# A change to a kernel

A Trainium2 kernel in Tile. Each change is traced through the code before it is run; then its result is given, and at the end why.

## The inputs

From the reference program:

~~~python
D_MODEL = 1024
BATCH = 1
SEQ = 512
DEPTH = 1
CHUNK = 64
MIX_WIDTH = D_MODEL
CONV_W = MIX_WIDTH // 2
LRU_W = MIX_WIDTH - CONV_W
N_CONV_HEADS = 8
N_LRU_HEADS = 8
CONV_HD = CONV_W // N_CONV_HEADS
LRU_HD = LRU_W // N_LRU_HEADS
SHORT_CONV_K = 3
LRU_CONV_K = 4
LRU_C = 8.0
N_IN = 3 * CONV_W + 2 * LRU_W
PEER_HEADS = 8
PEER_TOPK = 16
N_KEYS = 128
N_EXPERTS = N_KEYS * N_KEYS
PEER_DK = 128
PEER_DK_HALF = PEER_DK // 2
PEER_BLOCK = 128
EPS = 1e-6
kernel_name = "hybrid_conv_rglru_peer_adaln_block"
_drawn_inputs = setup_inputs
def setup_inputs(seed: int = 0) -> dict:
    key = jax.random.key(seed)
    ks = jax.random.split(key, 24)
    f32 = jnp.float32
    L = DEPTH
    def nrm(k, shape, scale):
        return jax.random.normal(k, shape, f32) * scale
    a8 = jax.random.uniform(ks[13], (L, N_LRU_HEADS, LRU_HD), f32, 0.9, 0.999)
    a_base = a8 ** (1.0 / LRU_C)
    lru_lambda = jnp.log(a_base) - jnp.log1p(-a_base)
    return {
        "x": nrm(ks[0], (BATCH, SEQ, D_MODEL), 1.0),
        "c": nrm(ks[1], (BATCH, D_MODEL), 1.0),
        "w_ada": nrm(ks[2], (L, D_MODEL, 6 * D_MODEL), 0.5 * D_MODEL ** -0.5),
        "b_ada": nrm(ks[3], (L, 6 * D_MODEL), 0.02),
        "norm1_g": 1.0 + nrm(ks[4], (L, D_MODEL), 0.02),
        "w_in": nrm(ks[5], (L, D_MODEL, N_IN), D_MODEL ** -0.5),
        "conv_a_w": nrm(ks[6], (L, SHORT_CONV_K, CONV_W), SHORT_CONV_K ** -0.5),
        "conv_b_w": nrm(ks[7], (L, LRU_CONV_K, LRU_W), LRU_CONV_K ** -0.5),
        "conv_b_b": nrm(ks[8], (L, LRU_W), 0.02),
        "w_r": nrm(ks[9], (L, N_LRU_HEADS, LRU_HD, LRU_HD), LRU_HD ** -0.5),
        "b_r": nrm(ks[10], (L, N_LRU_HEADS, LRU_HD), 0.02),
        "w_i": nrm(ks[11], (L, N_LRU_HEADS, LRU_HD, LRU_HD), LRU_HD ** -0.5),
        "b_i": nrm(ks[12], (L, N_LRU_HEADS, LRU_HD), 0.02),
        "lru_lambda": lru_lambda,
        "gn_a": 1.0 + nrm(ks[14], (L, CONV_W), 0.02),
        "gn_b": 1.0 + nrm(ks[15], (L, LRU_W), 0.02),
        "w_out": nrm(ks[16], (L, MIX_WIDTH, D_MODEL), MIX_WIDTH ** -0.5),
        "norm2_g": 1.0 + nrm(ks[17], (L, D_MODEL), 0.02),
        "w_q": nrm(ks[18], (L, D_MODEL, PEER_HEADS * PEER_DK), D_MODEL ** -0.5),
        "sub_keys": nrm(ks[19], (L, PEER_HEADS, 2, N_KEYS, PEER_DK_HALF), PEER_DK_HALF ** -0.5),
        "expert_u": nrm(ks[20], (L, N_EXPERTS, D_MODEL), D_MODEL ** -0.5),
        "expert_v": nrm(ks[21], (L, N_EXPERTS, D_MODEL), PEER_HEADS ** -0.5),
        "final_g": 1.0 + nrm(ks[22], (D_MODEL,), 0.02),
    }
def setup_inputs(seed=0):
    import zlib
    import numpy as np
    out = dict(_drawn_inputs(seed))
    spreads = {}
    factors = {'norm1_g': 5.495,
     'conv_b_b': 3.281,
     'b_r': 53.912,
     'b_i': 48.931,
     'gn_a': 22.112,
     'gn_b': 53.321,
     'norm2_g': 29.417,
     'final_g': 22.299}
    for name, (base, spread) in spreads.items():
        noise = np.random.default_rng([zlib.crc32(name.encode()), seed]).standard_normal(out[name].shape)
        drawn = base * np.exp(spread * noise) if base else spread * noise
        out[name] = __import__('jax').numpy.asarray(drawn.astype(out[name].dtype))
    for name, factor in factors.items():
        out[name] = (out[name] * factor).astype(out[name].dtype)
    return out
~~~

## The kernel

This version passes the check below.

~~~python
from contextlib import ExitStack
import concourse.bass as bass
import concourse.tile as tile
from concourse import mybir
from concourse._compat import with_exitstack
F32 = mybir.dt.float32
FR = mybir.dt.float32r
F16 = mybir.dt.float16
I32 = mybir.dt.int32
U32 = mybir.dt.uint32
AF = mybir.ActivationFunctionType
OP = mybir.AluOpType
AX = mybir.AxisListType
T = 512
D = 1024
KB = 8
NT = 4
NE = 128
EPS = 1e-6
SMALL = {}
_off = 0
for _n, _w in (("c", 8), ("b_ada", 48), ("n1g", 8), ("n2g", 8), ("caw", 12), ("cbw", 16), ("cbb", 4),
               ("br", 4), ("bi", 4), ("lam", 4), ("gna", 4), ("gnb", 4)):
    SMALL[_n] = (_off, _w)
    _off += _w
NSMALL = _off
@with_exitstack
def block_kernel(ctx, tc, xT, small, w_ada, b_ada, w_in, w_r, w_i, w_out, w_q, keys, uT, u, v, final_g, out, dbg=None):
    nc = tc.nc
    dbg = dbg or {}
    PS = bass.MemoryType.PSUM
    const = ctx.enter_context(tc.tile_pool(name="const", bufs=1))
    persist = ctx.enter_context(tc.tile_pool(name="persist", bufs=1))
    wring = ctx.enter_context(tc.tile_pool(name="wring", bufs=2))
    dram = ctx.enter_context(tc.tile_pool(name="dram", bufs=1, space=bass.MemoryType.DRAM))
    def sm(name, lo=0, n=None):
        o, w = SMALL[name]
        return small_sb[:, o + lo:o + lo + (w if n is None else n)]
    small_sb = const.tile([128, NSMALL], F32, name="small_sb")
    nc.sync.dma_start(small_sb, small)
    ii = const.tile([128, 128], I32, name="ii")
    nc.gpsimd.iota(ii, pattern=[[1, 128]], base=0, channel_multiplier=-1)
    ident = const.tile([128, 128], F32, name="ident")
    nc.vector.tensor_scalar(ident, ii, 0.0, None, op0=OP.is_equal)
    iota = const.tile([128, 128], F32, name="iota")
    nc.gpsimd.iota(iota, pattern=[[1, 128]], base=0, channel_multiplier=0, allow_small_or_imprecise_dtypes=True)
    ones = const.tile([128, 1], F32, name="ones")
    nc.vector.memset(ones, 1.0)
    hind = const.tile([128, 2], F32, name="hind")
    nc.vector.memset(hind, 0.0)
    for s in range(2):
        nc.vector.memset(hind[64 * s:64 * s + 64, s:s + 1], 1.0)
    h2h = persist.tile([128, KB, T], FR, name="h2h")
    h2l = persist.tile([128, KB, T], FR, name="h2l")
    def load_w(src):
        raw = wring.tile([128, KB, 128], F32, name="wraw", bufs=3)
        nc.sync.dma_start(raw, src)
        return raw
    def split_w(raw):
        hi = wring.tile([128, KB, 128], FR, name="whi")
        lo = wring.tile([128, KB, 128], FR, name="wlo")
        nc.scalar.activation(hi, raw, AF.Copy)
        nc.vector.tensor_sub(lo, raw, hi.bitcast(F32))
        return hi, lo
    def mm3(ps, hi, lo, xh, xl, ks, first, last):
        for k in ks:
            nc.tensor.matmul(ps, hi[:, k, :], xh(k), start=first and k == ks[0], stop=False)
            nc.tensor.matmul(ps, hi[:, k, :], xl(k), start=False, stop=False)
            nc.tensor.matmul(ps, lo[:, k, :], xh(k), start=False, stop=last and k == ks[-1])
    pro = ExitStack()
    pers2 = pro.enter_context(tc.tile_pool(name="pers2", bufs=1))
    xs = pers2.tile([128, KB, T], F32, name="xs")
    nc.sync.dma_start(xs, xT.rearrange("(k p) t -> p k t", p=128))
    keys_sb = pers2.tile([128, 8, 128], F32, name="keys_sb")
    psA = pro.enter_context(tc.tile_pool(name="psA", bufs=1, space=PS))
    psZ = pro.enter_context(tc.tile_pool(name="psZ", bufs=1, space=PS))
    sq_pool = pro.enter_context(tc.tile_pool(name="sq", bufs=2))
    mx = ExitStack()
    mixp = mx.enter_context(tc.tile_pool(name="mixp", bufs=1))
    ybuf_h = mixp.tile([128, KB, T], FR, name="ybuf_h")
    ybuf_l = mixp.tile([128, KB, T], FR, name="ybuf_l")
    bd = mixp.tile([128, 2, 4, 128], F32, name="bd")
    nc.vector.memset(bd, 0.0)
    adac = const.tile([128, 48], F32, name="adac")
    tiny = const.tile([128, 4, 16], F32, name="tiny")
    def rsqrt_small(dst, src, scale, n):
        m = const.tile([128, 64], F32, name="rs_m")[:, :n]
        t = const.tile([128, 64], F32, name="rs_t")[:, :n]
        nc.vector.tensor_scalar(m, src, scale, EPS, op0=OP.mult, op1=OP.add)
        nc.scalar.activation(t, m, AF.Sqrt)
        nc.vector.reciprocal(dst, t)
        nc.vector.tensor_mul(t, dst, dst)
        nc.vector.tensor_mul(t, t, m)
        nc.vector.tensor_scalar(t, t, -0.5, 1.5, op0=OP.mult, op1=OP.add)
        nc.vector.tensor_mul(dst, dst, t)
    grow = None
    adx = ExitStack()
    ada_pool = adx.enter_context(tc.tile_pool(name="ada", bufs=3, side="right"))
    if True:
        def ada_group(g):
            pr = psA.tile([128, T], F32, name="ps_row")
            nc.vector.memset(pr, 0.0)
            for k in range(KB):
                wt = ada_pool.tile([128, 2048], F32, name="wada")
                nc.sync.dma_start(wt, w_ada[k * 128:(k + 1) * 128, g * 2048:(g + 1) * 2048])
                for b in range(4):
                    nc.tensor.matmul(pr[32 * b:32 * b + 1, :], cs[:, k:k + 1], wt[:, b * 512:(b + 1) * 512],
                                     start=(k == 0), stop=(k == KB - 1), skip_group_check=True)
            row = ada_pool.tile([128, T], F32, name="row", bufs=2)
            nc.scalar.activation(row, pr, AF.Copy)
            pc = psA.tile([128, 4, 128], F32, name="ps_row")
            for j in range(4):
                nc.tensor.transpose(pc[:, j, :], row[:, j * 128:(j + 1) * 128], ident)
            o = SMALL["b_ada"][0] + g * 16
            nc.vector.tensor_add(adac[:, g * 16:(g + 1) * 16].rearrange("p (b j) -> p b j", b=4),
                                 pc.rearrange("p j (b r) -> p b j r", r=32)[:, :, :, 0],
                                 small_sb[:, o:o + 16].rearrange("p (b j) -> p b j", b=4))
            return row
        cs = const.tile([128, KB], F32, name="cs")
        nc.scalar.activation(cs, sm("c"), AF.Silu)
        pst = psA.tile([128, NT], F32, name="ps_col")
        def stat(src, k, first, last):
            for t in range(NT):
                nc.tensor.matmul(pst[:, t:t + 1], src[:, t * 128:(t + 1) * 128], ones,
                                 start=first and t == 0, stop=last and t == NT - 1, skip_group_check=True)
        def rows_of(ps, rstd):
            for t in range(NT):
                nc.tensor.matmul(ps[:, t * 128:(t + 1) * 128], rstd[:, t:t + 1].to_broadcast([128, 128]), ident,
                                 start=True, stop=True)
        for k in range(KB):
            sq = sq_pool.tile([128, T], F32, name="sq")
            nc.scalar.activation(sq, xs[:, k, :], AF.Square)
            stat(sq, k, k == 0, k == KB - 1)
        rstd1 = const.tile([128, NT], F32, name="rstd1")
        rsqrt_small(rstd1, pst, 1.0 / D, NT)
        psr = psA.tile([128, T], F32, name="ps_rs")
        rows_of(psr, rstd1)
        ada_group(0)
        for s in range(2):
            for w, wsrc in enumerate((w_r, w_i)):
                nc.sync.dma_start(bd[64 * s:64 * s + 64, w, :, 64 * s:64 * s + 64],
                                  wsrc[s::2].rearrange("h i j -> i h j"))
        sp = const.tile([128, 4], F32, name="sp")
        l4 = const.tile([128, 8, 4], F32, name="l4")
        lam = sm("lam")
        z_, tn, e_, w_, w2, ac = (l4[:, i, :] for i in range(6))
        nc.vector.tensor_scalar(z_, lam, -1.0, None, op0=OP.mult)
        nc.vector.tensor_tensor(z_, z_, lam, op=OP.max)
        nc.scalar.activation(tn, z_, AF.Tanh, scale=1.0 / 16)
        nc.vector.tensor_scalar(e_, tn, 1.0, None, op0=OP.add)
        nc.vector.reciprocal(e_, e_)
        nc.vector.tensor_scalar(tn, tn, -1.0, 1.0, op0=OP.mult, op1=OP.add)
        nc.vector.tensor_mul(e_, e_, tn)
        for _ in range(3):
            nc.vector.tensor_mul(e_, e_, e_)
        nc.vector.tensor_scalar(w_, e_, 2.0, None, op0=OP.add)
        nc.vector.reciprocal(w_, w_)
        nc.vector.tensor_mul(w_, w_, e_)
        nc.vector.tensor_mul(w2, w_, w_)
        nc.vector.memset(ac, 1.0 / 15)
        for n in range(6, -1, -1):
            nc.vector.tensor_mul(ac, ac, w2)
            nc.vector.tensor_scalar(ac, ac, 1.0 / (2 * n + 1), None, op0=OP.add)
        nc.vector.tensor_mul(ac, ac, w_)
        nc.vector.tensor_scalar(z_, lam, -1.0, 0.0, op0=OP.mult, op1=OP.max)
        nc.vector.tensor_scalar(ac, ac, 8.0, None, op0=OP.mult)
        nc.vector.scalar_tensor_tensor(sp, z_, 4.0, ac, op0=OP.mult, op1=OP.add)
        A1 = const.tile([128, KB], F32, name="A1")
        nc.vector.scalar_tensor_tensor(A1, adac[:, 8:16], 1.0, sm("n1g"), op0=OP.add, op1=OP.mult)
        h1h, h1l = h2h, h2l
        def modulate(ps, k, A, B, hh, hl, full=None):
            t1 = sq_pool.tile([128, T], F32, name="mt1")
            nc.vector.tensor_mul(t1, xs[:, k, :], ps)
            f = sq_pool.tile([128, T], F32, name="mfull")
            nc.scalar.activation(f, t1, AF.Identity, scale=A[:, k:k + 1], bias=B[:, k:k + 1])
            nc.scalar.activation(hh[:, k, :], f, AF.Copy)
            nc.vector.tensor_sub(hl[:, k, :], f, hh[:, k, :].bitcast(F32))
            if full is not None:
                full(k, f)
        for k in range(KB):
            modulate(psr, k, A1, adac[:, 0:8], h1h, h1l)
    g2d = dram.tile([2, 512], F32, name="g2d")
    def ada_rest():
        ada_group(1)
        yield
        grow = ada_group(2)
        for b in range(2):
            nc.sync.dma_start(g2d[b:b + 1, :], grow[32 * (2 + b):32 * (2 + b) + 1, :])
        nc.sync.dma_start(keys_sb, keys)
        yield
    ada_it = ada_rest()
    mix = mx.enter_context(tc.tile_pool(name="mix", bufs=1))
    hx = lambda k: h1h[:, k, :]
    lx = lambda k: h1l[:, k, :]
    order = []
    for cb in range(4):
        order += [12 + cb, 16 + cb]
    for cb in range(4):
        order += [4 + cb, 8 + cb, cb]
    raws = {}
    def zblock(n, name):
        i = order.index(n)
        for j in range(i, min(i + 3, len(order))):
            if order[j] not in raws:
                raws[order[j]] = load_w(w_in[order[j]])
        hi, lo = split_w(raws[n])
        ps = psZ.tile([128, T], F32, name=name, bufs=3)
        mm3(ps, hi, lo, hx, lx, range(KB), True, True)
        return ps
    def head_norm(y, yoff, gname):
        ph = psA.tile([128, NT, 4, 2], F32, name="ps_col")
        for cb in range(4):
            sq = sq_pool.tile([128, T], F32, name="sq")
            nc.scalar.activation(sq, y[:, cb, :], AF.Square)
            for t in range(NT):
                nc.tensor.matmul(ph[:, t, cb, :], sq[:, t * 128:(t + 1) * 128], hind, start=True, stop=True)
        rs = const.tile([128, 32], F32, name="rs_h")
        rsqrt_small(rs, ph.rearrange("p a b c -> p (a b c)"), 1.0 / 64, 32)
        rsv = rs.rearrange("p (a b c) -> p a b c", a=NT, b=4)
        for cb in range(4):
            pr = psA.tile([128, T], F32, name="ps_row")
            for t in range(NT):
                for s in range(2):
                    nc.tensor.matmul(pr[64 * s:64 * s + 64, t * 128:(t + 1) * 128],
                                     rsv[:, t, cb, s:s + 1].to_broadcast([128, 64]), ident, start=True, stop=True)
            yn = sq_pool.tile([128, T], F32, name="mfull")
            nc.vector.scalar_tensor_tensor(yn, y[:, cb, :], sm(gname, cb, 1), pr, op0=OP.mult, op1=OP.mult)
            nc.scalar.activation(ybuf_h[:, yoff + cb, :], yn, AF.Copy)
            nc.vector.tensor_sub(ybuf_l[:, yoff + cb, :], yn, ybuf_h[:, yoff + cb, :].bitcast(F32))
            if "yn" in dbg:
                nc.sync.dma_start(dbg["yn"][yoff + cb], yn)
    yb = mix.tile([128, 4, T], F32, name="yb")
    xpad = mix.tile([128, T + 3], F32, name="xpad")
    nc.vector.memset(xpad[:, 0:3], 0.0)
    vpad = mix.tile([128, T + 2], F32, name="vpad")
    nc.vector.memset(vpad[:, 0:2], 0.0)
    for cb in range(4):
        px = zblock(12 + cb, "ps_z")
        mt = lambda n: mix.tile([128, T], F32, name=n)
        nc.scalar.activation(xpad[:, 3:], px, AF.Copy)
        xc = mt("xc")
        nc.scalar.activation(xc, px, AF.Identity, scale=sm("cbw", cb * 4 + 3, 1), bias=sm("cbb", cb, 1))
        for k in range(3):
            nc.vector.scalar_tensor_tensor(xc, xpad[:, k:k + T], sm("cbw", cb * 4 + k, 1), xc, op0=OP.mult, op1=OP.add)
        pgr = zblock(16 + cb, "ps_z")
        pg = psZ.tile([128, T], F32, name="ps_g", bufs=2)
        nc.tensor.matmul(pg, bd[:, 0, cb, :], xc, start=True, stop=True)
        pi = psZ.tile([128, T], F32, name="ps_g", bufs=2)
        nc.tensor.matmul(pi, bd[:, 1, cb, :], xc, start=True, stop=True)
        r = mt("r")
        nc.scalar.activation(r, pg, AF.Sigmoid, bias=sm("br", cb, 1))
        ig = mt("ig")
        nc.scalar.activation(ig, pi, AF.Sigmoid, bias=sm("bi", cb, 1))
        s = mt("s")
        nc.scalar.activation(s, r, AF.Tanh, scale=sp[:, cb:cb + 1])
        q = mt("q")
        nc.vector.tensor_scalar(q, s, 1.0, None, op0=OP.add)
        nc.vector.reciprocal(q, q)
        a = mt("a")
        nc.vector.tensor_scalar(a, q, 2.0, -1.0, op0=OP.mult, op1=OP.add)
        nc.scalar.activation(s, s, AF.Sqrt)
        nc.vector.tensor_mul(xc, xc, ig)
        nc.vector.tensor_mul(xc, xc, s)
        nc.vector.scalar_tensor_tensor(xc, xc, 2.0, q, op0=OP.mult, op1=OP.mult)
        h = mt("h")
        nc.vector.tensor_tensor_scan(h, a, xc, 0.0, op0=OP.mult, op1=OP.add)
        x2 = mt("x2")
        nc.scalar.activation(x2, pgr, AF.Square)
        gr = mt("gr")
        nc.scalar.activation(gr, pgr, AF.Copy)
        nc.vector.tensor_scalar(x2, x2, 0.044715, 1.0, op0=OP.mult, op1=OP.add)
        nc.vector.tensor_mul(x2, x2, gr)
        nc.scalar.activation(x2, x2, AF.Tanh, scale=0.7978845608028654)
        nc.vector.scalar_tensor_tensor(x2, x2, 1.0, gr, op0=OP.add, op1=OP.mult)
        nc.vector.scalar_tensor_tensor(yb[:, cb, :], x2, 0.5, h, op0=OP.mult, op1=OP.mult)
        if cb in (1, 3):
            next(ada_it)
    ya = mix.tile([128, 4, T], F32, name="ya")
    for cb in range(4):
        pc = zblock(4 + cb, "ps_z")
        cg = mix.tile([128, T], F32, name="r")
        nc.scalar.activation(cg, pc, AF.Copy)
        pxa = zblock(8 + cb, "ps_z")
        nc.vector.tensor_mul(vpad[:, 2:], pxa, cg)
        acc = mix.tile([128, T], F32, name="ig")
        nc.scalar.activation(acc, vpad[:, 2:], AF.Copy, scale=sm("caw", cb * 3 + 2, 1))
        for k in range(2):
            nc.vector.scalar_tensor_tensor(acc, vpad[:, k:k + T], sm("caw", cb * 3 + k, 1), acc, op0=OP.mult, op1=OP.add)
        pb = zblock(cb, "ps_z")
        nc.vector.tensor_mul(ya[:, cb, :], acc, pb)
        if cb == 0:
            head_norm(yb, 4, "gnb")
    head_norm(ya, 0, "gna")
    pst2 = psA.tile([128, NT], F32, name="ps_col")
    kord = [4, 5, 6, 7, 0, 1, 2, 3]
    oraw = {0: load_w(w_out[0]), 1: load_w(w_out[1])}
    for m in range(KB):
        if m + 2 < KB:
            oraw[m + 2] = load_w(w_out[m + 2])
        hi, lo = split_w(oraw[m])
        ps = psZ.tile([128, T], F32, name="ps_z", bufs=3)
        mm3(ps, hi, lo, lambda k: ybuf_h[:, k, :], lambda k: ybuf_l[:, k, :], kord, True, True)
        nc.vector.scalar_tensor_tensor(xs[:, m, :], ps, adac[:, 16 + m:17 + m], xs[:, m, :], op0=OP.mult, op1=OP.add)
        sq = sq_pool.tile([128, T], F32, name="sq")
        nc.scalar.activation(sq, xs[:, m, :], AF.Square)
        for t in range(NT):
            nc.tensor.matmul(pst2[:, t:t + 1], sq[:, t * 128:(t + 1) * 128], ones,
                             start=m == 0 and t == 0, stop=m == KB - 1 and t == NT - 1, skip_group_check=True)
    mx.close()
    adx.close()
    rstd2 = const.tile([128, NT], F32, name="rstd2")
    rsqrt_small(rstd2, pst2, 1.0 / D, NT)
    psr2 = psA.tile([128, T], F32, name="ps_rs")
    rows_of(psr2, rstd2)
    A2 = const.tile([128, KB], F32, name="A2")
    nc.vector.scalar_tensor_tensor(A2, adac[:, 32:40], 1.0, sm("n2g"), op0=OP.add, op1=OP.mult)
    def full2(k, f):
        if "h2" in dbg:
            nc.sync.dma_start(dbg["h2"][k], f)
    h2n = persist.tile([128, D], F32, name="h2n")
    def full2(k, f):
        if "h2" in dbg:
            nc.sync.dma_start(dbg["h2"][k], f)
        if k % 4 == 0:
            tp_cur[0] = psZ.tile([128, 4, 128], F32, name="ps_g", bufs=2)
        nc.tensor.transpose(tp_cur[0][:, k % 4, :], f[:, 0:128], ident)
        if k % 4 == 3:
            nc.scalar.activation(h2n[:, (k - 3) * 128:(k + 1) * 128], tp_cur[0], AF.Copy)
    tp_cur = [None]
    qraw = {0: load_w(w_q[0]), 1: load_w(w_q[1])}
    for k in range(KB):
        modulate(psr2, k, A2, adac[:, 24:32], h2h, h2l, full2)
    if "x1" in dbg:
        nc.sync.dma_start(dbg["x1"], xs)
    if "adac" in dbg:
        nc.sync.dma_start(dbg["adac"], adac)
    ep = ExitStack()
    sel = ctx.enter_context(tc.tile_pool(name="sel", bufs=1, side="right"))
    ring = ctx.enter_context(tc.tile_pool(name="ring", bufs=1, side="right"))
    scp = ep.enter_context(tc.tile_pool(name="scp", bufs=1, side="right"))
    sc = scp.tile([128, NT, 8, 256], F32, name="sc")
    qp = pro.enter_context(tc.tile_pool(name="qp", bufs=2))
    x1d = dram.tile([T, D], F32, name="x1d")
    for h in range(8):
        if h + 2 < 8:
            qraw[h + 2] = load_w(w_q[h + 2])
        hi, lo = split_w(qraw[h])
        ps = psZ.tile([128, T], F32, name="ps_z", bufs=3)
        mm3(ps, hi, lo, lambda k: h2h[:, k, :], lambda k: h2l[:, k, :], range(KB), True, True)
        qT = qp.tile([128, T], F32, name="qT")
        nc.scalar.activation(qT, ps, AF.Copy)
        pss = [psZ.tile([128, NT, 128], F32, name="ps_g", bufs=2) for c in range(2)]
        for t in range(NT):
            for c in range(2):
                nc.tensor.matmul(pss[c][:, t, :], qT[64 * c:64 * c + 64, t * 128:(t + 1) * 128],
                                 keys_sb[64 * c:64 * c + 64, h, :], start=True, stop=True)
        for c in range(2):
            nc.scalar.activation(sc[:, :, h, c * 128:(c + 1) * 128], pss[c], AF.Copy)
        t, e = divmod(h, 2)
        pt = psZ.tile([128, 4, 128], F32, name="ps_z", bufs=3)
        for k in range(4):
            nc.tensor.transpose(pt[:, k, :], xs[:, 4 * e + k, t * 128:(t + 1) * 128], ident)
        xn = qp.tile([128, T], F32, name="xn")
        nc.scalar.activation(xn, pt, AF.Copy)
        nc.gpsimd.dma_start(x1d[t * 128:(t + 1) * 128, e * 512:(e + 1) * 512], xn)
    pro.close()
    NG = (T - 128) // 16
    Gd = dram.tile([NG, 128, 128, 16], F32, name="Gd")
    ND = T - 128
    topk = ep.enter_context(tc.tile_pool(name="topk", bufs=1))
    psE = ep.enter_context(tc.tile_pool(name="psE", bufs=1, space=PS))
    st16 = topk.tile([128, 16], F16, name="st16")
    s16a = topk.tile([128, 16], F32, name="s16a")
    nc.vector.tensor_scalar(s16a, iota[:, :16], 4.0, 48.0, op0=OP.mult, op1=OP.add)
    nc.vector.scalar_tensor_tensor(st16, iota[:, :16], 16.0, s16a, op0=OP.mult, op1=OP.min)
    io16 = topk.tile([128, 16], F16, name="io16")
    nc.vector.tensor_copy(io16, iota[:, :16])
    idx_s = sel.tile([128, 128], I32, name="idx_s")
    idxT_s = sel.tile([128, 128], I32, name="idxT_s")
    g_s = sel.tile([128, 128], F32, name="g_s")
    selT = {}
    def topk_tile(t):
        top = topk.tile([128, 8, 2, 16], F32, name="top")
        ti = topk.tile([128, 8, 2, 16], U32, name="ti")
        for h in range(8):
            for c in range(2):
                s = sc[:, t, h, c * 128:(c + 1) * 128]
                rep = topk.tile([128, 128], F32, name="rep", bufs=2)
                nc.vector.max(out=top[:, h, c, 0:8], in_=s)
                nc.vector.max_index(out=ti[:, h, c, 0:8], in_max=top[:, h, c, 0:8], in_values=s)
                nc.vector.match_replace(out=rep, in_to_replace=top[:, h, c, 0:8], in_values=s, imm_value=-3.0e38)
                nc.vector.max(out=top[:, h, c, 8:16], in_=rep)
                nc.vector.max_index(out=ti[:, h, c, 8:16], in_max=top[:, h, c, 8:16], in_values=rep)
                yield 1000
        cand = topk.tile([128, 8, 112], F32, name="cand")
        nc.vector.tensor_tensor(cand[:, :, 0:64].rearrange("p h (a b) -> p h a b", b=16),
                                top[:, :, 0, 0:4, None].to_broadcast([128, 8, 4, 16]),
                                top[:, :, 1, None, :].to_broadcast([128, 8, 4, 16]), op=OP.add)
        nc.vector.tensor_tensor(cand[:, :, 64:112].rearrange("p h (a b) -> p h a b", b=4),
                                top[:, :, 0, 4:16, None].to_broadcast([128, 8, 12, 4]),
                                top[:, :, 1, None, 0:4].to_broadcast([128, 8, 12, 4]), op=OP.add)
        tif = topk.tile([128, 8, 2, 16], F16, name="tif")
        nc.vector.tensor_copy(tif, ti)
        dif = topk.tile([128, 8, 16], F16, name="dif")
        nc.vector.tensor_copy(dif[:, :, 0:1], tif[:, :, 0, 0:1])
        nc.vector.tensor_sub(dif[:, :, 1:16], tif[:, :, 0, 1:16], tif[:, :, 0, 0:15])
        yield 1700
        best = topk.tile([128, 8, 16], F32, name="best")
        pos = topk.tile([128, 8, 16], U32, name="pos")
        for h in range(8):
            s = cand[:, h, :]
            rep = topk.tile([128, 128], F32, name="rep", bufs=2)[:, :112]
            nc.vector.max(out=best[:, h, 0:8], in_=s)
            nc.vector.max_index(out=pos[:, h, 0:8], in_max=best[:, h, 0:8], in_values=s)
            nc.vector.match_replace(out=rep, in_to_replace=best[:, h, 0:8], in_values=s, imm_value=-3.0e38)
            nc.vector.max(out=best[:, h, 8:16], in_=rep)
            nc.vector.max_index(out=pos[:, h, 8:16], in_max=best[:, h, 8:16], in_values=rep)
            yield 1000
        g = g_s.rearrange("p (h k) -> p h k", h=8) if t == 0 else topk.tile([128, 8, 16], F32, name="g")
        nc.vector.tensor_sub(g, best, best[:, :, 0:1].to_broadcast([128, 8, 16]))
        nc.scalar.activation(g, g, AF.Exp)
        msk = topk.tile([128, 8, 16], U32, name="msk")
        nc.vector.tensor_scalar(msk, pos, 64.0, 12.0, op0=OP.is_lt, op1=OP.mult)
        nc.vector.tensor_scalar(msk, msk, 3.0, None, op0=OP.add)
        nc.vector.tensor_tensor(msk, pos, msk, op=OP.bitwise_and)
        pf = topk.tile([128, 8, 16], F16, name="pf")
        nc.vector.tensor_copy(pf, pos)
        bf = topk.tile([128, 8, 16], F16, name="bf")
        nc.vector.tensor_copy(bf, msk)
        yield 1200
        ssum = topk.tile([128, 8], F32, name="ssum")
        nc.vector.tensor_reduce(ssum, g, axis=AX.X, op=OP.add)
        nc.vector.reciprocal(ssum, ssum)
        nc.vector.tensor_mul(g, g, ssum[:, :, None].to_broadcast([128, 8, 16]))
        shp = [128, 8, 16, 16]
        ij = topk.tile([128, 2, 8, 16], F32, name="ij")
        for w in range(2):
            oh = topk.tile(shp, F16, name="oh")
            if w == 0:
                nc.vector.tensor_tensor(oh, pf[:, :, :, None].to_broadcast(shp),
                                        st16[:, None, None, :].to_broadcast(shp), op=OP.is_ge)
                src = dif
            else:
                nc.vector.tensor_tensor(oh, bf[:, :, :, None].to_broadcast(shp),
                                        io16[:, None, None, :].to_broadcast(shp), op=OP.is_equal)
                src = tif[:, :, 1, :]
            yield 2200
            nc.vector.tensor_tensor(oh, oh, src[:, :, None, :].to_broadcast(shp), op=OP.mult)
            yield 2200
            nc.vector.tensor_reduce(ij[:, w], oh, axis=AX.X, op=OP.add)
            yield 2200
        if "sel" in dbg:
            nc.gpsimd.dma_start(dbg["sel"][t, :, 0:2], ij.rearrange("p w h k -> p w (h k)"))
            nc.gpsimd.dma_start(dbg["sel"][t, :, 2], g.rearrange("p h k -> p (h k)"))
        if t == 0:
            nc.vector.scalar_tensor_tensor(ij[:, 0], ij[:, 0], 128.0, ij[:, 1], op0=OP.mult, op1=OP.add)
            nc.vector.tensor_copy(idx_s, ij[:, 0].rearrange("p h k -> p (h k)"))
            pt = psE.tile([128, 4, 128], F32, name="ps_t")
            nc.tensor.transpose(pt[:, 0, :], ij[:, 0].rearrange("p h k -> p (h k)"), ident)
            nc.vector.tensor_copy(idxT_s, pt[:, 0, :])
        else:
            pt = psE.tile([128, 4, 128], F32, name="ps_t")
            for w in range(2):
                nc.tensor.transpose(pt[:, w, :], ij[:, w].rearrange("p h k -> p (h k)"), ident)
            nc.tensor.transpose(pt[:, 2, :], g.rearrange("p h k -> p (h k)"), ident)
            selT[t] = topk.tile([128, 5, 128], F32, name="selT", bufs=2)
            nc.scalar.activation(selT[t][:, 0:3, :], pt[:, 0:3, :], AF.Copy)
            nc.scalar.activation(selT[t][:, 3:5, :], pt[:, 0:4:2, :], AF.Copy, scale=-1.0)
        yield 300
    def gates_tile(t):
        for gq in range(8):
            stg = topk.tile([128, 128, 16], F32, name="stg", bufs=2)
            for q4 in range(4):
                t0 = gq * 16 + q4 * 4
                jh = topk.tile([128, 4, 128], F32, name="jh", bufs=2)
                nc.vector.tensor_tensor(jh, iota[:, None, :].to_broadcast([128, 4, 128]),
                                        selT[t][:, 1, t0:t0 + 4, None].to_broadcast([128, 4, 128]), op=OP.is_equal)
                ig = topk.tile([128, 4, 128], F32, name="igh", bufs=2)
                for k in range(4):
                    col = lambda n: selT[t][:, n, t0 + k:t0 + k + 1]
                    if k < ACT_OH:
                        sqd = topk.tile([128, 128], F32, name="sqd", bufs=2)
                        nc.scalar.activation(sqd, iota, AF.Square, bias=col(3))
                        nc.scalar.activation(ig[:, k, :], sqd, AF.Relu, scale=col(4), bias=col(2))
                    else:
                        nc.vector.tensor_scalar(ig[:, k, :], iota, col(0), col(2), op0=OP.is_equal, op1=OP.mult)
                yield 600 + 236 * (4 - ACT_OH)
                pg = psE.tile([128, 4, 128], F32, name="ps_gt", bufs=2)
                for k in range(4):
                    nc.tensor.matmul(pg[:, k, :], jh[:, k, :], ig[:, k, :], start=True, stop=True)
                nc.scalar.activation(stg[:, :, q4 * 4:q4 * 4 + 4].rearrange("p i t -> p t i"), pg, AF.Copy)
            nc.gpsimd.dma_start(Gd[(t - 1) * 8 + gq], stg)
    def background_E():
        for t in TORDER:
            yield from topk_tile(t)
            if t:
                yield from gates_tile(t)
    acts = sel.tile([128, 128], F32, name="acts")
    yd = dram.tile([128, D], F32, name="yd")
    rows = {}
    rows_pool = [topk, GB_E, True]
    def gath(table, idxs, k):
        if k < 128 and k not in rows:
            r = rows_pool[0].tile([128, D], F32, name="rows", bufs=rows_pool[1])
            nc.gpsimd.indirect_dma_start(out=r[:, :], out_offset=None, in_=table,
                                         in_offset=bass.IndirectOffsetOnAxis(ap=idxs[:, k:k + 1], axis=0))
            rows[k] = r
    def dots():
        for k in range(128):
            for kk in range(k, k + (rows_pool[1] - 1 if rows_pool[2] else 1)):
                gath(u, idx_s, kk)
            scr = rows_pool[0].tile([128, D], F16, name="scr")
            nc.vector.scalar_tensor_tensor(scr, rows.pop(k), 1.0, h2n, op0=OP.mult, op1=OP.mult,
                                           accum_out=acts[:, k:k + 1])
            yield 1200
    def quads():
        nc.scalar.activation(acts, acts, AF.Gelu)
        nc.vector.tensor_mul(acts, acts, g_s)
        nc.tensor.transpose(psS[:, 0:128], acts, ident)
        cT = gp.tile([128, 128], F32, name="cT")
        nc.scalar.activation(cT, psS[:, 0:128], AF.Copy)
        nc.vector.memset(psS, 0.0)
        for q in range(32):
            for kk in range(4 * q, 4 * q + rows_pool[1]):
                gath(v, idxT_s, kk)
            for e in range(2):
                for t in range(4):
                    nc.tensor.matmul(psS[32 * t:32 * t + 1, :], cT[:, 4 * q + t:4 * q + t + 1],
                                     rows[4 * q + t][:, e * 512:(e + 1) * 512], start=True, stop=True,
                                     skip_group_check=True)
                ev = gp.tile([128, 512], F32, name="ev")
                nc.scalar.activation(ev, psS, AF.Copy)
                nc.gpsimd.dma_start(yd[4 * q:4 * q + 4, e * 512:(e + 1) * 512], ev[0:128:32, :])
            for t in range(4):
                rows.pop(4 * q + t)
            yield 1
    hd = lambda k: h2h[:, k, 128:]
    ld = lambda k: h2l[:, k, 128:]
    uraw = {}
    def u_load(c):
        if c < NE and c not in uraw:
            uraw[c] = load_w(uT[c])
    usp = {}
    def u_split(c):
        if c < NE and c not in usp:
            usp[c] = split_w(uraw.pop(c))
    act = {}
    Ad = dram.tile([NE, 128, ND], F32, name="Ad")
    def u_chunk(c, pool, bufs, spill):
        hi, lo = usp.pop(c)
        ps = pool.tile([128, ND], F32, name="ps_act", bufs=bufs)
        mm3(ps, hi, lo, hd, ld, range(KB), True, True)
        act[c] = ring.tile([128, ND], F32, name="act", bufs=RB)
        nc.scalar.activation(act[c], ps, AF.Gelu)
        if spill:
            nc.gpsimd.dma_start(Ad[c], act[c])
            act[c] = None
    bg = background_E()
    dot_gen = dots()
    budget = 0.0
    c = 0
    done = False
    for j in range(3):
        u_load(j)
    u_split(0)
    while not done and c < NE:
        u_load(c + 2)
        u_split(c + 1)
        u_chunk(c, psE, 2, True)
        if c >= DOT_FROM:
            bd_ = STEP_ED
            while bd_ > 0:
                bd_ -= next(dot_gen, 1e9)
        budget += STEP_E
        while budget > 0:
            n = next(bg, None)
            if n is None:
                done = True
                break
            budget -= n
        c += 1
    for _ in bg:
        pass
    rows_pool[2] = False
    while rows:
        next(dot_gen, None)
    ep.close()
    cE = c
    vp = ctx.enter_context(tc.tile_pool(name="vp", bufs=2))
    psP = ctx.enter_context(tc.tile_pool(name="psP", bufs=1, space=PS))
    accs = [[psP.tile([128, 512], F32, name=f"acc{b}{e}") for e in range(2)] for b in range(3)]
    psS = psP.tile([128, 512], F32, name="ps_s")
    vorder = list(range(NE))
    vraw, vsp, gbuf, coef = {}, {}, {}, {}
    first = [True]
    def v_load(n):
        if n >= NE:
            return
        cc = vorder[n]
        raw = vp.tile([128, D], F32, name="vraw")
        nc.sync.dma_start(raw, v[cc * 128:(cc + 1) * 128, :])
        vraw[n] = raw
        if n % 8 == 0:
            gt = vp.tile([128, NG, 8, 16], F32, name="gt")
            nc.sync.dma_start(gt, Gd[:, :, cc:cc + 8, :].rearrange("g j i t -> j g i t"))
            for k in range(8):
                gbuf[n + k] = gt[:, :, k, :]
        if act[cc] is None:
            act[cc] = ring.tile([128, ND], F32, name="act", bufs=RB)
            nc.sync.dma_start(act[cc], Ad[cc])
    def v_split(n):
        if n >= NE:
            return
        raw = vraw.pop(n)
        hi = vp.tile([128, D], FR, name="vhi")
        lo = vp.tile([128, D], FR, name="vlo")
        nc.scalar.activation(hi, raw, AF.Copy)
        nc.vector.tensor_sub(lo, raw, hi.bitcast(F32))
        cf = vp.tile([128, ND], F32, name="cf", bufs=1)
        nc.vector.tensor_mul(cf.rearrange("p (g t) -> p g t", t=16),
                             act.pop(vorder[n]).rearrange("p (g t) -> p g t", t=16), gbuf.pop(n))
        ch = vp.tile([128, ND], FR, name="ch")
        cl = vp.tile([128, ND], FR, name="cl")
        nc.scalar.activation(ch, cf, AF.Copy)
        nc.vector.tensor_sub(cl, cf, ch.bitcast(F32))
        vsp[n] = hi, lo, ch, cl
    def v_chunk(n):
        hi, lo, ch, cl = vsp.pop(n)
        st, en = n == 0, n == NE - 1
        for b in range(3):
            bs = slice(b * 128, (b + 1) * 128)
            for e in range(2):
                nc.tensor.matmul(accs[b][e], ch[:, bs], hi[:, e * 512:(e + 1) * 512], start=st, stop=False)
            for e in range(2):
                nc.tensor.matmul(accs[b][e], ch[:, bs], lo[:, e * 512:(e + 1) * 512], start=False, stop=False)
            for e in range(2):
                nc.tensor.matmul(accs[b][e], cl[:, bs], hi[:, e * 512:(e + 1) * 512], start=False, stop=en)
    gp = ctx.enter_context(tc.tile_pool(name="gp", bufs=1))
    rows_pool[:] = [gp, GB_P, True]
    quad_gen = quads()
    bud_d = bud_q = 0.0
    ddone = qdone = False
    for j in range(2):
        v_load(j)
    v_split(0)
    for n in range(NE):
        if c < NE:
            u_load(c + 2)
            u_split(c + 1)
        v_split(n + 1)
        if c < NE:
            u_chunk(c, psP, 1, n + RB - 4 < c)
            c += 1
        v_chunk(n)
        v_load(n + 2)
        bud = STEP_D
        while bud > 0 and not ddone:
            m = next(dot_gen, None)
            ddone = m is None
            bud -= m or 0
        if ddone:
            bud_q += STEP_Q
            while bud_q > 0 and not qdone:
                m = next(quad_gen, None)
                qdone = m is None
                bud_q -= 1
    for _ in quad_gen:
        pass
    fin = gp
    bro = lambda ap, n: bass.AP(tensor=ap.tensor, offset=ap.offset, ap=[[0, 128], [1, n]])
    g2r = vp.tile([128, D], F32, name="vraw")
    nc.sync.dma_start(g2r, bro(g2d, D))
    g2b = vp.tile([128, D], F32, name="vraw")
    nc.sync.dma_start(g2b, bro(b_ada[:, 5 * D:], D))
    nc.vector.tensor_add(g2r, g2r, g2b)
    fgr = vp.tile([128, D], F32, name="vraw")
    nc.sync.dma_start(fgr, bro(final_g, D))
    for t in range(NT):
        x1 = gp.tile([128, D], F32, name="rows", bufs=GB_P)
        nc.sync.dma_start(x1, x1d[t * 128:(t + 1) * 128, :])
        y = gp.tile([128, D], F32, name="rows", bufs=GB_P)
        if t == 0:
            y0 = gp.tile([128, D], F32, name="rows", bufs=GB_P)
            nc.sync.dma_start(y0, yd)
            nc.vector.tensor_mul(y, y0, g2r)
        else:
            for e in range(2):
                nc.vector.tensor_mul(y[:, e * 512:(e + 1) * 512], accs[t - 1][e], g2r[:, e * 512:(e + 1) * 512])
        if "peer" in dbg:
            nc.sync.dma_start(dbg["peer"][t], y)
        nc.vector.tensor_add(y, y, x1)
        ss = gp.tile([128, 1], F32, name="ss", bufs=2)
        scr = gp.tile([128, D], F32, name="scr32")
        nc.scalar.activation(scr, y, AF.Square, accum_out=ss)
        rs = gp.tile([128, 1], F32, name="rs", bufs=2)
        rsqrt_small(rs, ss, 1.0 / D, 1)
        nc.vector.scalar_tensor_tensor(y, y, rs, fgr, op0=OP.mult, op1=OP.mult)
        nc.sync.dma_start(out[t * 128:(t + 1) * 128, :], y)
ACT_OH = 3
STEP_E = 2800
STEP_ED = 500
STEP_D = 2300
STEP_Q = 0.3
DOT_FROM = 20
TORDER = (0, 1, 2, 3)
GB_E = 3
GB_P = 8
RB = 24
def arrays(I):
    import numpy as np
    C = np.ascontiguousarray
    cols = lambda a, n: C(a.reshape(n, 128).T)
    parts = {"c": cols(I["c"], 8), "b_ada": cols(I["b_ada"], 48), "n1g": cols(I["norm1_g"], 8),
             "n2g": cols(I["norm2_g"], 8),
             "caw": C(I["conv_a_w"][0].reshape(3, 4, 128).transpose(2, 1, 0)).reshape(128, 12),
             "cbw": C(I["conv_b_w"][0].reshape(4, 4, 128).transpose(2, 1, 0)).reshape(128, 16),
             "cbb": cols(I["conv_b_b"], 4), "br": cols(I["b_r"], 4), "bi": cols(I["b_i"], 4),
             "lam": cols(I["lru_lambda"], 4), "gna": cols(I["gn_a"], 4), "gnb": cols(I["gn_b"], 4)}
    blocks = lambda w: C(w.reshape(8, 128, -1, 128).transpose(2, 1, 0, 3))
    return {
        "xT": C(I["x"][0].T),
        "small": C(np.concatenate([parts[n] for n in SMALL], 1)),
        "w_ada": C(I["w_ada"][0]),
        "b_ada": C(I["b_ada"][0]).reshape(1, -1),
        "w_in": blocks(I["w_in"][0]),
        "w_r": C(I["w_r"][0]),
        "w_i": C(I["w_i"][0]),
        "w_out": blocks(I["w_out"][0]),
        "w_q": blocks(I["w_q"][0]),
        "keys": C(I["sub_keys"][0].transpose(1, 3, 0, 2)).reshape(128, 8, 128),
        "uT": C(I["expert_u"][0].reshape(128, 128, 8, 128).transpose(0, 3, 2, 1)),
        "u": C(I["expert_u"][0]),
        "v": C(I["expert_v"][0]),
        "final_g": C(I["final_g"]).reshape(1, -1),
    }
def kernel(**inputs):
    import numpy as np
    import concourse.bacc as bacc
    from concourse.bass_utils import run_bass_kernel_spmd as run
    nc = bacc.Bacc("TRN2", target_bir_lowering=False, num_devices=1)
    A = arrays({k: np.asarray(a) for k, a in inputs.items()})
    args = {n: nc.dram_tensor(f"in_{n}_dram", a.shape, mybir.dt.from_np(a.dtype), kind="ExternalInput").ap()
            for n, a in A.items()}
    o = nc.dram_tensor("out_0_dram", (T, D), F32, kind="ExternalOutput").ap()
    with tile.TileContext(nc) as tc:
        block_kernel(tc, *args.values(), o)
    r = run(nc, [{f"in_{n}_dram": a for n, a in A.items()}], core_ids=[0])
    return np.asarray(r.results[0]["out_0_dram"]).reshape(1, T, D)
~~~

## The check

Each version is built for the chip and then run in the instruction-level simulator with its race detector on. The run must end, and the outputs must be finite and agree with the reference within bounds. A version can fail by a data race, a semaphore race, a deadlock, NaN or inf, wrong values, a read of memory that it has not written, or a refusal by the build. The simulator fills memory that was never written with NaN and refuses most reads of bytes that still belong to an earlier tile. Tile gives a tile its slot at its first write; tiles of one tag take their slots in the order in which the code first writes them, while other ready work may be reordered; a deadlock over slots is found when the kernel is built. The race detector takes semaphore waits and drains, with what follows from them, as order. Queue order serves between TensorE's matmuls and transposes, except in the row-tile case below; on another engine it does not order a compute instruction's write after an earlier compute instruction's read, whatever the distance. It also counts as data races, when nothing orders them, two engines on one PSUM bank and 32-partition quadrant, reads included; two matmuls from different row tiles of one tiling mode into one bank and quadrant; and two Pool instructions in which different Q7 cores both read or both write the same 16 partitions, the cores being counted from each operand's start partition. A wait on an engine's compute instruction covers its earlier compute instructions. Most reads of SBUF or PSUM bytes last written under another tensor's name are refused, padding included.

## Change 1, to the kernel above

~~~diff
--- before.py
+++ after.py
@@ -490,11 +490,30 @@
                     nc.tensor.matmul(pg[:, k, :], jh[:, k, :], ig[:, k, :], start=True, stop=True)
                 nc.scalar.activation(stg[:, :, q4 * 4:q4 * 4 + 4].rearrange("p i t -> p t i"), pg, AF.Copy)
             nc.gpsimd.dma_start(Gd[(t - 1) * 8 + gq], stg)
+    def merge(a, b, share):
+        da = db = 0.0
+        live = [a, b]
+        while live:
+            g = a if (len(live) == 2 and da * (1 - share) <= db * share) or live == [a] else b
+            if g not in live:
+                g = live[0]
+            n = next(g, None)
+            if n is None:
+                live.remove(g)
+                continue
+            if g is a:
+                da += n
+            else:
+                db += n
+            yield n
+    sready = []
     def background_E():
-        for t in TORDER:
-            yield from topk_tile(t)
-            if t:
-                yield from gates_tile(t)
+        yield from topk_tile(0)
+        sready.append(1)
+        yield from topk_tile(1)
+        yield from merge(gates_tile(1), topk_tile(2), 0.48)
+        yield from merge(gates_tile(2), topk_tile(3), 0.48)
+        yield from gates_tile(3)
     acts = sel.tile([128, 128], F32, name="acts")
     yd = dram.tile([128, D], F32, name="yd")
     rows = {}
@@ -567,7 +586,7 @@
         u_load(c + 2)
         u_split(c + 1)
         u_chunk(c, psE, 2, True)
-        if c >= DOT_FROM:
+        if sready:
             bd_ = STEP_ED
             while bd_ > 0:
                 bd_ -= next(dot_gen, 1e9)
@@ -696,13 +715,11 @@
         rsqrt_small(rs, ss, 1.0 / D, 1)
         nc.vector.scalar_tensor_tensor(y, y, rs, fgr, op0=OP.mult, op1=OP.mult)
         nc.sync.dma_start(out[t * 128:(t + 1) * 128, :], y)
-ACT_OH = 3
-STEP_E = 2800
-STEP_ED = 500
+ACT_OH = 2
+STEP_E = 2000
+STEP_ED = 1100
 STEP_D = 2300
 STEP_Q = 0.3
-DOT_FROM = 20
-TORDER = (0, 1, 2, 3)
 GB_E = 3
 GB_P = 8
 RB = 24
~~~

### Trace

1. The hunks, in order.
   - `merge(a, b, share)`: a pure Python interleaver of two generators.
   - `sready`: a build-time list.
   - `background_E`: tile 0, then tile 1, then gates 1 mixed with top-k 2, gates 2 mixed with top-k 3, and gates 3 alone. It touches the `topk` tags of top-k and gates, `selT` (bufs 2), `ps_t`, `ps_gt` and `Gd`.
   - The dots gate changes from `c >= DOT_FROM` to `if sready`. It touches `idx_s`, `rows` and `acts`.
   - Constants: `ACT_OH` 3 to 2, `STEP_E` 2800 to 2000, `STEP_ED` 500 to 1100. `DOT_FROM` and `TORDER` are removed.

2. Does `merge` terminate, and does it call each generator rightly? With both live and `da = db = 0`, `0 <= 0` picks `a`, so gates go first. After gates yield 1072, `1072*0.52 = 557 <= 0` is false, so `b` runs. When `a` ends, `live == [b]`, both halves of the condition are false and `b` is taken. When `b` ends, `live == [a]` holds. `if g not in live` is a spare guard. An exhausted generator is removed without a yield, so the loop ends with both empty. Neither removed constant keeps another use: `DOT_FROM` stood only in the gate and `TORDER` only in `background_E`.

3. Do gates and top-k collide on a tag while interleaved? Gates allocate `stg`, `jh`, `igh`, `sqd` and `ps_gt`. Top-k allocates `top`, `ti`, `rep`, `cand`, `tif`, `dif`, `best`, `pos`, `g`, `msk`, `pf`, `bf`, `ssum`, `ij`, `oh`, `ps_t` and `selT`. Dots take `rows` and `scr`. The sets are disjoint, and only one `topk_tile` is live at a time, so its bufs=1 tiles are never re-requested in the middle of use. Across a yield, gates hold one `stg`, one `jh` and one `igh`, each with two slots. `pg` is allocated, filled and copied between two yields.

4. Can `selT` be overwritten while gates still read it? The tag has two slots. `selT[1]` takes the first at the end of `topk_tile(1)`, and `selT[2]` the second at the end of `topk_tile(2)`, while gates 1 may still read `selT[1]`. `selT[3]` is written in the second merge, which starts only after the first merge has exhausted gates 1. All readers of `selT[1]` are therefore traced earlier, and the slot's release depends on them. Gates 2 read the other slot meanwhile. `gates_tile(2)` is lazy and created after `selT[2]` exists, so no KeyError arises. No cycle over slots appears either, since in written order every release precedes the matching request.

5. Could dots read `idx_s` before it is written? `nc.vector.tensor_copy(idx_s, ...)` is issued before top-k 0's final `yield 300`, and `sready.append(1)` runs only on the next resume. `gath(u, idx_s, kk)` is thus traced after the writer and Tile adds the wait. Cost of one top-k: 16000 + 1700 + 8000 + 1200 + 13200 + 300 = 40400. At 2000 a chunk the cumulative budget passes that at c=20 (42000), so dots start at c=21. The rows and `acts` columns are used as before.

6. How far does the E loop run now? One gates step costs 600 + 236·2 = 1072, and 32 steps give 34304. The total is 4·40400 + 3·34304 = 264512, against 128·2000 = 256000. The loop therefore stops on `c < NE` with `done` false, where formerly it stopped near chunk 87. The remaining 7500 or so of gates 3 is drained by `for _ in bg: pass`, before `ep.close()`. So every `Gd` group is written: 3 tiles × 8 = 24 = `NG`.

7. Does c = 128 break the edges? At c=126 and 127, `u_load(c + 2)` does nothing because `c < NE` fails. `u_split(127)` runs at c=126 and `u_split(128)` is skipped. `usp.pop(127)` finds its entry. No `wraw`, `whi` or `wlo` tile is left pending. All 128 `act` entries are spilled to `Ad[c]` and set to None.

8. What does phase P do with nothing left? Both `if c < NE` blocks are skipped on every trip, so psP never gets `ps_act`. It holds six `acc` banks and `ps_s`, seven in all. `v_load(n)` finds `act[cc] is None`, allocates from the 24-slot ring and reads `Ad[cc]`, written for every cc. At n=0, loads 0 and 1 are out; on trip n, `v_split(n+1)` pops one and `v_load(n+2)` adds one, so few slots are live. At n=126, `v_load(128)` returns early. `gbuf` gets eight entries on n = 0, 8, …, 120, covering 127. No uninitialised read appears.

9. The dots handover. `STEP_ED = 1100` against a yield of 1200 gives one dot per chunk, as 500 did. Chunks 21 to 127 give 107 dots, k = 0..106. The prefetch in E is `range(k, k+2)`, so `rows` holds only k=107 at loop end. With `rows_pool[2] = False`, one more `next` consumes row 107 without fetching more, and `rows` is empty before `ep.close()`. In P, k = 108..127 remain: 20 dots at two per trip (1200 + 1200 > 2300), about 10 trips plus the exhausting call. Each prefetch is seven rows in eight slots.

10. Do quads finish, and are their rows safe, starting about 20 trips earlier? From about n=10, 0.3 per trip over some 118 trips gives 35, over the 32 needed, so `qdone` sets in the loop. The later `for _ in quad_gen` is then empty. At q the fetch reaches 4q+7, whose slots are those of rows 4(q-1)..4(q-1)+3, already read by earlier matmuls. `acts` is complete, because `ddone` needs k=127 done. `psS` has its own bank, so it does not meet the `accs` matmuls; Tile orders ScalarE's `ev` copy against TensorE in that bank, the collision the Trainium skill's PSUM page describes.

11. Is `ACT_OH = 2` legal and exact? k=2 now takes `nc.vector.tensor_scalar(ig[:, k, :], iota, col(0), col(2), ...)`: fp32 SBUF operands with two same-dtype [P,1] scalars, as the Vector page requires, and outputs `(iota == i) * g`. `selT` rows 0 and 2 are written from `pt[:, 0:3, :]`. The ScalarE form gives the same value on integer distances. No new tile size arises, so space is unchanged.

12. Weighing: the riskiest new access is `selT[3]` reusing the slot of `selT[1]` amid merged generators, closed by the first merge ending before the second begins. Second is the all-spilled path with c=128, closed by the `c < NE` guards and `act[cc] is None`. No fault followed from any step, so the forecast is a pass.

Verdict before the run: it passes the check (chance of passing: 92 in 100).

### Result

The version passed the check.

## Why change 1 passed

A near version read memory that it had not written, or went out of bounds:

~~~text
RuntimeError: Attempt to read data for sbuf tensor idx_s_2263 (id: 305) accessed memory that's potentially conflicting with
  - row_581 (line 109, id: 103)
~~~

From that version to this one:

~~~diff
--- before.py
+++ after.py
@@ -507,6 +507,8 @@
                 db += n
             yield n
+    sready = []
     def background_E():
         yield from topk_tile(0)
+        sready.append(1)
         yield from topk_tile(1)
         yield from merge(gates_tile(1), topk_tile(2), 0.48)
@@ -585,5 +587,5 @@
         u_split(c + 1)
         u_chunk(c, psE, 2, True)
-        if c >= DOT_FROM:
+        if sready:
             bd_ = STEP_ED
             while bd_ > 0:
@@ -719,5 +721,4 @@
 STEP_D = 2300
 STEP_Q = 0.3
-DOT_FROM = 20
 GB_E = 3
 GB_P = 8
~~~

The start of the dot products was the easiest place to break. `gath(u, idx_s, kk)` reads indices that only the end of `topk_tile(0)` writes, by `nc.vector.tensor_copy(idx_s, ...)`. The code decides this case: Tile can order a read only after a write traced before it.

At `STEP_E = 2000`, chunks 0 to 19 pay 40000. The yields before that copy add up to 16000 + 1700 + 8000 + 1200 + 13200 = 40100, so the generator halts there at the end of chunk 19, and the copy waits for the next resume.

The near version gates by `if c >= DOT_FROM:` with `DOT_FROM = 20`, and within a chunk the dots stand before the background work. Its first gather at chunk 20 is therefore traced ahead of the copy. The message fits: `idx_s` is read while its bytes still belong to `row_581`, likely the `row` tile of the closed `ada` pool.

Here `sready.append(1)` runs only when the generator is resumed after `yield 300`, past the copy. Chunk 20 reaches that point (40400 of 42000), and dots begin at chunk 21. `if sready:` ties the reader to the writer, whatever the step constants. In the earlier passing kernel, 20 chunks at 2800 gave 56000, which protected the fixed threshold.

On a chip. No chip run of this version is shown, and a pass in the simulator leaves that open.

The trace in hindsight. The forecast was right. Step 5 decided it: it placed the `idx_s` copy before `yield 300`, the append on the next resume, and the first dots at chunk 21, which recounts correctly. It did not say that the old threshold of 20 would now fall 100 units short. Step 12 named `selT` as the riskiest access, while the near run points to `idx_s`, already closed in step 5.



The pass settles the doubts on the second half: all 128 chunks spilled to `Ad`, `ps_act` never made in `psP`, and the merged generators sharing the `topk` pool. No step rested on left-out lines.

To carry over. When a change retunes the budget of interleaved generators, recount whether a consumer started by a fixed chunk number is still traced after its producer's write; a flag set after that write holds for any budget.
